# A change to a kernel

A Trainium2 kernel in raw Bass for eight cores. Each change is traced through the code before it is run; then its result is given, and at the end why.

## The inputs

From the reference program:

~~~python
D_MODEL = 1024
BATCH = 8
SEQ = 4096
DEPTH = 1
GRID_W = 64
CTX_LEN = 256
D_SSD = D_MODEL
SSD_HEADDIM = 64
SSD_HEADS = D_SSD // SSD_HEADDIM
SSD_GROUPS = 4
SSD_HEADS_PER_GROUP = SSD_HEADS // SSD_GROUPS
SSD_STATE = 128
CONV_W = 5
CHUNK = 128
CONV_DIM = D_SSD + 2 * SSD_GROUPS * SSD_STATE
D_FOURIER = D_MODEL // 2
FOURIER_GROUPS = 4
FOURIER_CH = D_FOURIER // FOURIER_GROUPS
D_MIX = D_SSD + D_FOURIER
D_PROJ = D_SSD + CONV_DIM + 2 * SSD_HEADS + D_FOURIER
N_EXPERT_GROUPS = 4
EXPERTS_PER_GROUP = 8
N_EXPERTS = N_EXPERT_GROUPS * EXPERTS_PER_GROUP
TOP_K_INNER = 2
D_EXPERT = D_MODEL // 2
EXPERT_BLOCK = 128
EPS = 1e-6
def setup_inputs(seed: int = 0) -> dict:
    key = jax.random.key(seed)
    ks = jax.random.split(key, 26)
    f32 = jnp.float32
    def nrm(k, shape, scale):
        return jax.random.normal(k, shape, f32) * scale
    def gain(k, shape):
        return 1.0 + 0.05 * jax.random.normal(k, shape, f32)
    dt0 = jnp.exp(jax.random.uniform(ks[10], (DEPTH, 2, SSD_HEADS), f32,
                                     math.log(1e-3), math.log(1e-1)))
    dt_bias = dt0 + jnp.log(-jnp.expm1(-dt0))
    a_log = jnp.log(jax.random.uniform(ks[11], (DEPTH, 2, SSD_HEADS), f32, 1.0, 16.0))
    return {
        'x': nrm(ks[0], (BATCH, SEQ, D_MODEL), 1.0),
        'c': nrm(ks[1], (BATCH, D_MODEL), 1.0),
        'ctx': nrm(ks[2], (BATCH, CTX_LEN, D_MODEL), 1.0),
        'c_ctx': nrm(ks[3], (D_MODEL,), 1.0),
        'w_mod': nrm(ks[4], (DEPTH, D_MODEL, 6 * D_MODEL), D_MODEL ** -0.5),
        'b_mod': nrm(ks[5], (DEPTH, 6 * D_MODEL), 0.02),
        'norm1': gain(ks[6], (DEPTH, D_MODEL)),
        'w_in': nrm(ks[7], (DEPTH, D_MODEL, D_PROJ), D_MODEL ** -0.5),
        'conv_w': nrm(ks[8], (DEPTH, CONV_W, CONV_DIM), CONV_W ** -0.5),
        'conv_b': nrm(ks[9], (DEPTH, CONV_DIM), 0.02),
        'dt_bias': dt_bias,
        'a_log': a_log,
        'd_skip': gain(ks[12], (DEPTH, SSD_HEADS)),
        'ssd_norm': gain(ks[13], (DEPTH, D_SSD)),
        'w_four': nrm(ks[14], (DEPTH, FOURIER_GROUPS, FOURIER_CH, FOURIER_CH), FOURIER_CH ** -0.5),
        'w_out': nrm(ks[15], (DEPTH, D_MIX, D_MODEL), D_MIX ** -0.5),
        'norm2': gain(ks[16], (DEPTH, D_MODEL)),
        'w_rg': nrm(ks[17], (DEPTH, D_MODEL, N_EXPERT_GROUPS), D_MODEL ** -0.5),
        'b_rg': nrm(ks[18], (DEPTH, N_EXPERT_GROUPS), 0.01),
        'w_re': nrm(ks[19], (DEPTH, N_EXPERT_GROUPS, D_MODEL, EXPERTS_PER_GROUP), D_MODEL ** -0.5),
        'b_re': nrm(ks[20], (DEPTH, N_EXPERT_GROUPS, EXPERTS_PER_GROUP), 0.01),
        'w_eg': nrm(ks[21], (DEPTH, N_EXPERTS, D_MODEL, D_EXPERT), D_MODEL ** -0.5),
        'w_eu': nrm(ks[22], (DEPTH, N_EXPERTS, D_MODEL, D_EXPERT), D_MODEL ** -0.5),
        'w_ed': nrm(ks[23], (DEPTH, N_EXPERTS, D_EXPERT, D_MODEL), D_EXPERT ** -0.5),
        'final_norm': gain(ks[24], (D_MODEL,)),
    }
~~~

## The kernel

This version passes the check below. Parts that the changes do not touch are left out, as marked.

~~~python
import contextlib
import numpy as np
import ml_dtypes
import concourse.bass as bass
import concourse.mybir as mybir
from concourse.bass_utils import run_bass_kernel_spmd
F32 = mybir.dt.float32
BF16 = mybir.dt.bfloat16
ALU = mybir.AluOpType
AF = mybir.ActivationFunctionType
AX = mybir.AxisListType
D = 1024
KC = 8
# ... lines 14 to 16 left out
NT = T // 128
# ... lines 18 to 20 left out
def _consts():
# ... lines 22 to 32 left out
    c["cs"] = np.concatenate([np.cos(ang), -np.sin(ang)], axis=1).astype(np.float32).astype(ml_dtypes.bfloat16)
    n = (128 * np.arange(32)[None, :] + k[:, None]).astype(np.int64)
    kk = (512 * np.arange(8)[:, None] + np.arange(512)[None, :]).astype(np.int64)
    m = (n[None, :, :, None] * kk[:, None, None, :]) % 4096
    a = (2.0 * np.pi / 4096.0) * m.astype(np.float64)
    tab = np.stack([np.cos(a), np.sin(a)], axis=3)
    c["dft_tab"] = np.ascontiguousarray(tab.astype(np.float32).astype(ml_dtypes.bfloat16))
    return c
_CONSTS = None
def _get_consts():
    global _CONSTS
# ... lines 44 to 51 stand in the diff
PP_N1, PP_BMOD, PP_N2, PP_SN = 0, 8, 56, 64
ORTHO = 1.0 / float(np.sqrt(4096.0 * 128.0))
def build():
    nc = bass.Bass("TRN2", target_bir_lowering=False)
    def din(name, shape, dt=F32):
        return nc.dram_tensor(name, list(shape), dt, kind="ExternalInput").ap()
    def dtmp(name, shape, dt):
        return nc.dram_tensor(name, list(shape), dt).ap()
    x_d = din("x", [T, D])
    ctx_d = din("ctx", [TC, D])
    cvec_d = din("cvec", [128, KC, 2])
# ... lines 63 to 66 left out
    w_in_d = din("w_in", [D, DPROJ])
    cpar_d = din("cpar", [128, 16, 6])
    rbig_d = din("rbig", [128, 6, D])
    rp_d = din("rp", [128, 128])
    masks_d = din("masks", [128, 5, 128])
    w_four_d = din("w_four", [4, 128, 128])
    w_out_d = din("w_out", [1536, D])
    wr_d = din("wr", [128, KC, 36])
    w_eg_d = din("w_eg", [32, 128, KC, 512])
    w_eu_d = din("w_eu", [32, 128, KC, 512])
# ... lines 77 to 84 stand in the diff
    x1_s = dtmp("x1_s", [T, D], F32)
# ... lines 86 to 93 stand in the diff
    bt_s = dtmp("bt_s", [TA, 512], BF16)
    y_s = dtmp("y_s", [T, 1024], F32)
    yb_s = dtmp("yb_s", [T, 1024], F32)
    w_in_v = w_in_d.rearrange("(kc p) n -> p kc n", p=128)
    w_mod_v = w_mod_d.rearrange("(kc p) n -> p kc n", p=128)
    xs_v = xs_s.rearrange("(i p) c -> p i c", p=128)
# ... lines 100 to 107 stand in the diff
        return scope[0].enter_context(nc.sbuf_tensor("sb_" + name, list(shape), dt))
    def sem(name):
        return stk.enter_context(nc.semaphore(name))
    @contextlib.contextmanager
    def region():
        prev = scope[0]
        with contextlib.ExitStack() as inner:
            scope[0] = inner
            yield
        scope[0] = prev
    with stk, nc.Block() as block:
        banks = [stk.enter_context(nc.psum_tensor("ps_bank%d" % i, [128, 512], F32)) for i in range(8)]
        psm, pst, psA = banks[0], banks[1:3], banks[3:7]
        ident_f = sb("ident_f", [128, 128])
        ident_b = sb("ident_b", [128, 128], BF16)
# ... lines 123 to 137 left out
        with region():
# ... lines 139 to 168 left out
            with region():
# ... lines 170 to 173 left out
                cbm = [[sb("cbm%d_%d" % (c, i), [128, 128], BF16) for i in range(2)] for c in range(4)]
                Rb = [[sb("Rb%d_%d" % (c, i), [128, 512]) for i in range(2)] for c in range(4)]
                Eb = [sb("Eb%d" % c, [128, 512]) for c in range(4)]
                MTb = [[sb("MTb%d_%d" % (c, i), [128, 512], BF16) for i in range(2)] for c in range(4)]
                tmpb = [[sb("tmpb%d_%d" % (c, i), [128, 256]) for i in range(2)] for c in range(4)]
                yout = [[sb("yout%d_%d" % (c, i), [128, 256]) for i in range(2)] for c in range(4)]
                xdb = [[sb("xdb%d_%d" % (c, i), [128, 256], BF16) for i in range(2)] for c in range(4)]
                xddb = [[sb("xddb%d_%d" % (c, i), [128, 256], BF16) for i in range(2)] for c in range(4)]
                h32 = [sb("h32_%d" % c, [128, 256]) for c in range(4)]
                h16 = [sb("h16_%d" % c, [128, 256], BF16) for c in range(4)]
# ... lines 184 to 190 stand in the diff
            with region():
                wz = sb("wz", [128, KC, 1024], BF16)
# ... lines 193 to 226 left out
            Asum = sb("Asum", [128, NT * 32])
            rank = sb("rank", [128, NT, 32])
# ... lines 229 to 254 stand in the diff
            yb2 = [sb("yb2_%d" % i, [128, D]) for i in range(NF)]
            x1f = [sb("x1f%d" % i, [128, D]) for i in range(NF)]
# ... lines 257 to 272 left out
        def mod_sp(sp):
            sp.dma_start(out=ident_f[:, :], in_=ident_f_d[:, :]).then_inc(d_const, 16)
            sp.dma_start(out=ident_b[:, :], in_=ident_b_d[:, :]).then_inc(d_const, 16)
# ... lines 276 to 283 left out
        def mod_act(act):
            act.wait_ge(d_const, 64)
            act.activation(out=svec[:, :, :], in_=cvec[:, :, :], func=AF.Silu).then_inc(s_silu, 1)
# ... lines 287 to 290 left out
        def mod_pe(pe):
            pe.wait_ge(s_silu, 1)
            for blk in range(12):
                b = wm[blk % 2]
                pe.wait_ge(d_wm[blk % 2], 16 * (blk // 2 + 1))
                if blk >= 4:
# ... lines 297 to 300 left out
                    for kc in range(KC):
                        mm = pe.matmul(banks[1 + blk % 2][:, :], lhsT=svb[:, kc, :], rhs=b[:, kc, :], start=(kc == 0), stop=(kc == KC - 1))
                    mm.then_inc(s_modg, 1)
                for j in range(4):
                    cj = blk * 4 + j
                    for kc in range(KC):
                        mm = pe.matmul(psm[:, cj * 2:cj * 2 + 2], lhsT=b[:, kc, j * 128:(j + 1) * 128], rhs=svec[:, kc, :],
                                       start=(kc == 0), stop=(kc == KC - 1))
                mm.then_inc(s_modc, 1)
        def mod_dve(dve):
            dve.wait_ge(s_silu, 1)
            dve.wait_ge(s_svb, 1)
            dve.tensor_copy(out=svb[:, :, :], in_=svec[:, :, 0:1].to_broadcast([128, KC, 128])).then_inc(s_svb, 1)
            dve.wait_ge(d_rbig, 32)
            for blk in range(4, 12):
                gi, hb = GI[blk], blk % 2
                dve.wait_ge(s_modg, blk - 3)
                dve.tensor_tensor(out=g12[:, gi, hb * 512:(hb + 1) * 512], in0=banks[1 + hb][:, :],
                                  in1=rbig[:, gi, hb * 512:(hb + 1) * 512], op=ALU.add).then_inc(s_g12, 1)
            dve.wait_ge(s_modc, 12)
            dve.tensor_tensor(out=modT[:, :, :], in0=psm[:, 0:96].rearrange("p (c two) -> p c two", two=2),
                              in1=pp[:, PP_BMOD:PP_BMOD + 48].unsqueeze(2).to_broadcast([128, 48, 2]), op=ALU.add).then_inc(s_g12, 1)
            dve.wait_ge(s_g12, 9)
            dve.scalar_tensor_tensor(out=scA[:, :, :], in0=modT[:, 8:16, :], scalar=1.0,
# ... lines 325 to 331 stand in the diff
            return ctx_d[i * 128:(i + 1) * 128, :] if i < 2 else x_d[(i - 2) * 128:(i - 1) * 128, :]
        def norm1_sp(sp):
# ... lines 334 to 357 left out
        def norm1_pe(pe):
            for i in range(NTA):
                ptb = pst[i % 2][:, :].bitcast(BF16)
# ... lines 361 to 363 left out
                for kc in range(KC):
                    mm = pe.transpose(ptb[:, kc * 128:(kc + 1) * 128], xn[i % 2][:, kc * 128:(kc + 1) * 128], ident_b[:, :])
                mm.then_inc(s_ut_tr, 1)
        def norm1_dve(dve):
            dve.wait_ge(s_rs, 1)
            dve.reciprocal(out=rs[:, :], in_=rs[:, :]).then_inc(s_rs, 1)
            for i in range(NTA):
                which = 1 if i < 2 else 0
                dve.wait_ge(s_ut_tr, i + 1)
                if i >= 2:
                    dve.wait_ge(s_uT, i - 1)
# ... lines 375 to 382 stand in the diff
                pool.tensor_tensor(out=uT[:, :, i * 128:(i + 1) * 128], in0=utmp[i % 2][:, :, :],
                                   in1=modT[:, 0:8, which:which + 1].to_broadcast([128, KC, 128]), op=ALU.add).then_inc(s_uT, 1)
# ... lines 385 to 389 left out
        d_cast = [sem("d_cast%d" % i) for i in range(4)]
        s_pre0, s_cmm, s_cev, s_tap, s_silu2 = sem("s_pre0"), sem("s_cmm"), sem("s_cev"), sem("s_tap"), sem("s_silu2")
# ... lines 392 to 398 stand in the diff
            for n in range(first, min(last, 96)):
                if n >= 4:
                    pool.wait_ge(d_cast[n % 4], 16 * (n // 4))
                pool.dma_start(out=cast_list[n][0], in_=cast_list[n][1]).then_inc(d_cast[n % 4], 16)
# ... lines 403 to 406 left out
        def conv_sp(sp):
# ... lines 408 to 410 left out
            for cc in range(16):
# ... lines 412 to 414 left out
                if cc < 12:
                    sp.wait_ge(s_ctk, 5 * cc + 5)
                    dst = xs_v[:, :, cc * 128:(cc + 1) * 128] if cc < 8 else bt_v[:, :, (cc - 8) * 128:(cc - 7) * 128]
                    sp.dma_start(out=dst, in_=tokb[:, :, :]).then_inc(d_tokb, 16)
# ... lines 419 to 435 left out
        def conv_pe(pe):
            for cc in range(16):
# ... lines 438 to 440 left out
                for tb in range(9):
# ... lines 442 to 445 left out
                    for kc in range(KC):
                        mm = pe.matmul(psA[g % 4][:, 0:n], lhsT=wb[:, kc, j * 128:(j + 1) * 128], rhs=uT[:, kc, tok0:tok0 + n],
                                       start=(kc == 0), stop=(kc == KC - 1))
                    mm.then_inc(s_cmm, 1)
                if cc < 12:
                    pe.wait_ge(s_silu2, 2 * cc + 2)
                    for gi in range(5):
# ... lines 453 to 455 left out
                        ptb = pst[q % 2][:, :].bitcast(BF16)
                        for i in range(8 * gi, min(8 * gi + 8, NTA)):
                            mm = pe.transpose(ptb[:, (i % 8) * 128:(i % 8 + 1) * 128], post[cc % 2][:, i * 128:(i + 1) * 128], ident_b[:, :])
# ... lines 459 to 461 left out
            for c3 in range(3):
                for i in range(16 * c3, min(16 * c3 + 16, NTA)):
                    for kc in range(KC):
                        mm = pe.matmul(psA[c3][:, (i % 16) * 32:(i % 16 + 1) * 32], lhsT=uT[:, kc, i * 128:(i + 1) * 128], rhs=wdt[:, kc, :],
# ... lines 466 to 476 left out
        def conv_act(act):
            act.wait_ge(s_pre0, 2)
            for cc in range(16):
# ... lines 480 to 482 left out
                for tb in range(9):
                    n, _, off = tb_span(tb)
# ... lines 485 to 555 left out
        def fproj_pe(pe):
            pe.wait_ge(d_wf, 16)
            for k in range(32):
# ... lines 559 to 562 left out
                for kc in range(KC):
                    mm = pe.matmul(psA[k % 4][:, :], lhsT=wf[:, kc, g * 128:(g + 1) * 128], rhs=uT[:, kc, tok0:tok0 + 512],
# ... lines 565 to 925 left out
        def out_pe(pe):
            pe.wait_ge(d_e2, 32)
            pe.wait_ge(d_e, 32)
            for n in range(NE):
# ... lines 930 to 947 left out
                for c in range(2):
# ... lines 949 to 951 left out
                    for kc in range(KC):
                        mm = pe.transpose(ptb[:, kc * 128:(kc + 1) * 128], yzb[c][:, kc * 128:(kc + 1) * 128], ident_b[:, :])
                    mm.then_inc(s_om[c], 1)
                for nb in range(2):
                    for c in range(2):
                        i = 2 * n + c
                        pe.wait_ge(s_ov[c], ov(n, V_CAT))
                        for k in range(12):
                            lh = catT[c][:, k, :] if k < 8 else four_sb[:, k - 8, i * 128:(i + 1) * 128]
                            mm = pe.matmul(banks[4 * c + 1 + nb][:, :], lhsT=lh, rhs=wout[:, k, nb * 512:(nb + 1) * 512], start=(k == 0), stop=(k == 11))
                        mm.then_inc(s_om[c], 1)
                for h2 in range(2):
                    for c in range(2):
                        pe.wait_ge(s_op[c], op_(n, P_H))
                        for k4 in range(4):
                            kc = 4 * h2 + k4
                            mm = pe.transpose(banks[4 * c + 1 + h2][:, k4 * 128:(k4 + 1) * 128], hn[c][:, kc * 128:(kc + 1) * 128], ident_f[:, :])
                        mm.then_inc(s_om[c], 1)
                for c in range(2):
                    pe.wait_ge(s_oa[c], oa(n, A_HT))
                    pe.wait_ge(s_ov[c], ov(n, V_HT))
                    for kc in range(KC):
                        mm = pe.matmul(banks[4 * c + 3][:, 0:36], lhsT=hT32[c][:, kc, :], rhs=wr[:, kc, :], start=(kc == 0), stop=(kc == KC - 1))
# ... lines 975 to 1058 left out
        s_rt = sem("s_rt")
# ... lines 1060 to 1069 left out
        def route_dve(dve):
# ... lines 1071 to 1083 left out
            dve.tensor_tensor(out=r_le[:, :, :, :], in0=lgall[:, :, 4:36].rearrange("p t (g x) -> p t g x", x=8),
                              in1=rp[:, 84:116].rearrange("p (g x) -> p g x", x=8).unsqueeze(1).to_broadcast([128, NT, 4, 8]), op=ALU.add).then_inc(s_rt, 1)
            dve.wait_ge(s_rt, 8)
            dve.tensor_tensor(out=r_le[:, :, :, :], in0=r_le[:, :, :, :], in1=r_oh[:, :, :].unsqueeze(3).to_broadcast([128, NT, 4, 8]), op=ALU.mult).then_inc(s_rt, 1)
            dve.wait_ge(s_rt, 9)
            dve.tensor_reduce(out=r_sel[:, :, :], in_=r_le[:, :, :, :].rearrange("p t g x -> p t x g"), axis=AX.X, op=ALU.add).then_inc(s_rt, 1)
            dve.wait_ge(s_rt, 10)
            dve.tensor_reduce(out=r_m1[:, :], in_=r_sel[:, :, :], axis=AX.X, op=ALU.max).then_inc(s_rt, 1)
            dve.wait_ge(s_rt, 11)
            dve.tensor_tensor(out=r_o1[:, :, :], in0=r_sel[:, :, :], in1=bc(r_m1[:, :], 8), op=ALU.is_equal).then_inc(s_rt, 1)
            dve.wait_ge(s_rt, 12)
            dve.scalar_tensor_tensor(out=r_s2[:, :, :], in0=r_o1[:, :, :], scalar=-1.0e30, in1=r_sel[:, :, :], op0=ALU.mult, op1=ALU.add).then_inc(s_rt, 1)
            dve.wait_ge(s_rt, 13)
            dve.tensor_reduce(out=r_m2[:, :], in_=r_s2[:, :, :], axis=AX.X, op=ALU.max).then_inc(s_rt, 1)
            dve.wait_ge(s_rt, 14)
            dve.tensor_tensor(out=r_o2[:, :, :], in0=r_s2[:, :, :], in1=bc(r_m2[:, :], 8), op=ALU.is_equal).then_inc(s_rt, 1)
            dve.tensor_tensor(out=r_e2[:, :], in0=r_m2[:, :], in1=r_m1[:, :], op=ALU.subtract).then_inc(s_rt, 1)
            dve.wait_ge(s_rt, 17)
            dve.tensor_scalar(out=gates[:, 0, :], in0=r_e2[:, :], scalar1=1.0, scalar2=None, op0=ALU.add).then_inc(s_rt, 1)
# ... lines 1103 to 1105 left out
            dve.tensor_tensor(out=gates[:, 0, :], in0=gates[:, 0, :], in1=r_sg[:, :], op=ALU.mult).then_inc(s_rt, 1)
            dve.wait_ge(s_rt, 20)
            dve.tensor_tensor(out=gates[:, 1, :], in0=gates[:, 0, :], in1=r_e2[:, :], op=ALU.mult).then_inc(s_rt, 1)
            for j, o in enumerate((r_o1, r_o2)):
                dve.tensor_tensor(out=gx(OH[j]), in0=o[:, :, :].unsqueeze(2).to_broadcast([128, NT, 4, 8]),
                                  in1=r_oh[:, :, :].unsqueeze(3).to_broadcast([128, NT, 4, 8]), op=ALU.mult).then_inc(s_rt, 1)
            dve.wait_ge(s_rt, 23)
            dve.tensor_tensor(out=Asum[:, :], in0=OH[0][:, :, :].rearrange("p t e -> p (t e)"), in1=OH[1][:, :, :].rearrange("p t e -> p (t e)"),
                              op=ALU.add).then_inc(s_rt, 1)
# ... lines 1115 to 1119 left out
            for ti in range(1, NT):
                dve.wait_ge(s_rt, 32 + ti)
                dve.tensor_tensor(out=PTb[:, ti, :], in0=PTb[:, ti - 1, :], in1=TTb[:, ti - 1, :], op=ALU.add).then_inc(s_rt, 1)
            dve.wait_ge(s_rt, 64)
# ... lines 1124 to 1131 stand in the diff
            for ex in range(1, 32):
                dve.wait_ge(s_rt, 68 + ex)
                dve.tensor_tensor(out=sblk[:, ex:ex + 1], in0=sblk[:, ex - 1:ex], in1=nblk[:, ex - 1:ex], op=ALU.add).then_inc(s_rt, 1)
            dve.wait_ge(s_rt, 100)
# ... lines 1136 to 1307 stand in the diff
        d_fnb, s_fv, s_fp, s_fa = sem("d_fnb"), sem("s_fv"), sem("s_fp"), sem("s_fa")
        def final_sp(sp):
# ... lines 1310 to 1322 left out
        def final_pool(pool):
            def gather(m):
                for j, t in enumerate((ya, yb2)):
                    pool.indirect_dma_start(out=t[m % NF][:, :], out_offset=None, in_=y_sorted[:, :],
                                            in_offset=bass.IndirectOffsetOnAxis(ap=sloti[:, j, m:m + 1], axis=0)).then_inc(d_ya[m % NF], 16)
            for m in range(NF - 1):
                gather(m)
            for i in range(NT):
# ... lines 1331 to 1337 left out
                pool.tensor_tensor(out=o1[:, :], in0=o1[:, :], in1=g12[:, 1, :], op=ALU.mult).then_inc(s_fp, 1)
                pool.wait_ge(s_fp, 2 * i + 1)
                pool.wait_ge(d_x1f[i % NF], 16 * (i // NF + 1))
                pool.tensor_tensor(out=o1[:, :], in0=o1[:, :], in1=x1f[i % NF][:, :], op=ALU.add).then_inc(s_fp, 1)
        def final_act(act):
            for i in range(NT):
                par = i % 2
                act.wait_ge(s_fp, 2 * i + 2)
                if i >= 2:
                    act.wait_ge(d_out[par], 16 * (i // 2))
# ... lines 1348 to 1352 left out
        def final_dve(dve):
            dve.wait_ge(d_fnb, 16)
            for i in range(NT):
                q, par = i % NF, i % 2
# ... lines 1357 to 1479 left out
def _prep_inputs(inputs, b):
# ... lines 1481 to 1517 left out
    wr = np.concatenate([g("w_rg")[0], g("w_re")[0].transpose(1, 0, 2).reshape(D, 32)], axis=1)
    m["wr"] = np.ascontiguousarray(wr.reshape(KC, 128, 36).transpose(1, 0, 2))
# ... lines 1520 to 1531 stand in the diff
    m["masks"] = np.ascontiguousarray(np.stack([c["m_le"], c["m_gt"], c["m_ge"], c["m_lt"], c["ones"]], axis=1))
    m["ident_f"] = c["ident_f"]
    m["ident_b"] = c["ident_b"]
    return m
def kernel(**inputs):
# ... lines 1537 to 1539 left out
    return np.stack([r["out"] for r in res.results], axis=0)
~~~

## The check

Each version is built for the chip and then run in the instruction-level simulator with its race detector on. The run must end, and the outputs must be finite and agree with the reference within bounds. A version can fail by a data race, a semaphore race, a deadlock, NaN or inf, wrong values, a read of memory that it has not written, or a refusal by the build. The simulator fills memory that was never written with NaN and refuses most reads of bytes that still belong to an earlier tile. The race detector takes semaphore waits and drains, with what follows from them, as order. Queue order serves between TensorE's matmuls and transposes, except in the row-tile case below; on another engine it does not order a compute instruction's write after an earlier compute instruction's read, whatever the distance. It also counts as data races, when nothing orders them, two engines on one PSUM bank and 32-partition quadrant, reads included; two matmuls from different row tiles of one tiling mode into one bank and quadrant; and two Pool instructions in which different Q7 cores both read or both write the same 16 partitions, the cores being counted from each operand's start partition. A wait on an engine's compute instruction covers its earlier compute instructions. Most reads of SBUF or PSUM bytes last written under another tensor's name are refused, padding included.

## Change 1, to the kernel above

~~~diff
--- before.py
+++ after.py
@@ -44,8 +44,11 @@
     if _CONSTS is None:
         _CONSTS = _consts()
     return _CONSTS
-BS = 512
-NB = 48
+BS = 128
+NB = 96
+NSTR = 4
+NPS = NB // NSTR
+SKIP = 8192.0
 NDT = NTA * 32
 I32 = mybir.dt.int32
 RP_DTB, RP_ALOG, RP_DSKIP = 0, 32, 64
@@ -77,8 +80,7 @@
     w_ed_d = din("w_ed", [32, 128, 4, D])
     cs_d = din("cs", [128, 256], BF16)
     dft_d = din("dft_tab", [8, 128, 32, 2, 512], BF16)
-    hc_d = din("hc", [128, 128])
-    zeros_d = din("zeros", [2048, D], BF16)
+    hc_d = din("hc", [128, 136])
     out_d = nc.dram_tensor("out", [T, D], F32, kind="ExternalOutput").ap()
     f_s = dtmp("f_s", [4, 128, T], BF16)
     four_s = dtmp("four_s", [4, 128, T], BF16)
@@ -86,8 +88,7 @@
     h_s = dtmp("h_s", [T, D], BF16)
     hs_sorted = dtmp("hs_sorted", [NB * BS, D], BF16)
     y_sorted = dtmp("y_sorted", [NB * BS, D], F32)
-    wgs = dtmp("wgs", [32 * 128, 4096], BF16)
-    wus = dtmp("wus", [32 * 128, 4096], BF16)
+    wgu = dtmp("wgu", [32 * 128, 8192], BF16)
     wds = dtmp("wds", [32 * 128, 4096], BF16)
     bc_s = dtmp("bc_s", [8, 128, TA], BF16)
     xs_s = dtmp("xs_s", [TA, 1024], BF16)
@@ -100,8 +101,6 @@
     bt_v = bt_s.rearrange("(i p) c -> p i c", p=128)
     four_v = four_s.rearrange("g p t -> p g t")
     y_v = [y_s.rearrange("(i p) c -> p i c", p=128), yb_s.rearrange("(i p) c -> p i c", p=128)]
-    hs_v = hs_sorted.rearrange("(b s p) d -> b p s d", s=4, p=128)
-    ys_v = y_sorted.rearrange("(b s p) d -> b p s d", s=4, p=128)
     stk = contextlib.ExitStack()
     scope = [stk]
     def sb(name, shape, dt=F32):
@@ -184,7 +183,7 @@
         gates = sb("gates", [128, 2, NT])
         sloti = sb("sloti", [128, 2, NT], I32)
         widx = sb("widx", [128, NB], I32)
-        hc = sb("hc", [128, 128])
+        hc = sb("hc", [128, 136])
         masksE = sb("masksE", [128, 2, 128])
         with region():
             lgall = sb("lgall", [128, NT, 36])
@@ -229,26 +228,26 @@
             TTb = sb("TTb", [128, NT, 32])
             PTb = sb("PTb", [128, NT, 32])
             cnt = sb("cnt", [128, 32])
-            cmpj = sb("cmpj", [128, 32, 16])
+            cmpj = sb("cmpj", [128, 32, 32])
             nblk = sb("nblk", [128, 32])
             sblk = sb("sblk", [128, 32])
             eblk = sb("eblk", [128, 32])
             cmpb = sb("cmpb", [128, NB, 32])
             ebf = sb("ebf", [128, NB])
+            same = sb("same", [128, NB])
             tmpr = sb("tmpr", [128, NT, 32])
             slotf = sb("slotf", [128, 2, NT])
-        NH = 4
+        NH, NY = 4, 4
         with region():
             hsb = [sb("hsb%d" % i, [128, D], BF16) for i in range(NH)]
-        with region():
-            Wg = [[sb("Wg%d_%d" % (c, i), [128, KC * 512], BF16) for i in range(2)] for c in range(2)]
-            Wu = [[sb("Wu%d_%d" % (c, i), [128, KC * 512], BF16) for i in range(2)] for c in range(2)]
-            Wd = [[sb("Wd%d_%d" % (c, i), [128, 4 * D], BF16) for i in range(2)] for c in range(2)]
-            hsblk = [[sb("hsblk%d_%d" % (c, i), [128, 4, D], BF16) for i in range(2)] for c in range(2)]
-            hTblk = [sb("hTblk%d" % c, [128, KC, BS], BF16) for c in range(2)]
-            actT = [sb("actT%d" % c, [128, 4, BS], BF16) for c in range(2)]
-            sgb = [[sb("sgb%d_%d" % (c, i), [128, 512]) for i in range(2)] for c in range(2)]
-            yblk = [[sb("yblk%d_%d" % (c, i), [128, D]) for i in range(2)] for c in range(2)]
+            Wgu = [sb("Wgu%d" % s, [128, 2 * KC * 512], BF16) for s in range(NSTR)]
+            Wd = [sb("Wd%d" % s, [128, 4 * D], BF16) for s in range(NSTR)]
+            hsblk = [sb("hsblk%d" % i, [128, D], BF16) for i in range(NH)]
+            hTb = [sb("hTx%d" % i, [128, KC, 128], BF16) for i in range(2)]
+            sgb = [sb("sgb%d" % i, [128, 512]) for i in range(2)]
+            actb = [sb("actb%d" % i, [128, 512], BF16) for i in range(2)]
+            actT = [sb("actT%d" % i, [128, 4, 128], BF16) for i in range(2)]
+            yblk = [sb("yblk%d" % i, [128, D]) for i in range(NY)]
         NF = 3
         with region():
             ya = [sb("ya%d" % i, [128, D]) for i in range(NF)]
@@ -325,7 +324,6 @@
                                      in1=pp[:, PP_N1:PP_N1 + 8].unsqueeze(2).to_broadcast([128, KC, 2]), op0=ALU.add, op1=ALU.mult)
             dve.scalar_tensor_tensor(out=g12[:, 3, :], in0=g12[:, 3, :], scalar=1.0, in1=rbig[:, 4, :], op0=ALU.add, op1=ALU.mult)
             dve.scalar_tensor_tensor(out=scB[:, :], in0=modT[:, 32:40, 0], scalar=1.0, in1=pp[:, PP_N2:PP_N2 + 8], op0=ALU.add, op1=ALU.mult)
-        d_zero = sem("d_zero")
         d_x = [sem("d_x%d" % i) for i in range(3)]
         s_sq, s_rs, s_xn, s_ut_tr, s_utm, s_uT = sem("s_sq"), sem("s_rs"), sem("s_xn"), sem("s_ut_tr"), sem("s_utm"), sem("s_uT")
         def xsrc(i):
@@ -375,8 +373,6 @@
                 dve.tensor_tensor(out=utmp[i % 2][:, :, :], in0=pst[i % 2][:, :].bitcast(BF16).rearrange("p (k t) -> p k t", k=KC),
                                   in1=scA[:, :, which:which + 1].to_broadcast([128, KC, 128]), op=ALU.mult).then_inc(s_utm, 1)
         def norm1_pool(pool):
-            for b in range(12):
-                pool.dma_start(out=hs_sorted[b * 2048:(b + 1) * 2048, :], in_=zeros_d[:, :]).then_inc(d_zero, 16)
             for i in range(NTA):
                 which = 1 if i < 2 else 0
                 pool.wait_ge(s_utm, i + 1)
@@ -392,7 +388,7 @@
         s_ctr, s_ctk, s_dtm, s_dtv, s_dta = sem("s_ctr"), sem("s_ctk"), sem("s_dtm"), sem("s_dtv"), sem("s_dta")
         CL = TA + 4
         cast_list = []
-        for src, dst in ((w_eg_d, wgs), (w_eu_d, wus), (w_ed_d, wds)):
+        for src, dst in ((w_eg_d, wgu[:, 0:4096]), (w_eu_d, wgu[:, 4096:8192]), (w_ed_d, wds)):
             for ex in range(32):
                 cast_list.append((dst[ex * 128:(ex + 1) * 128, :], src.rearrange("e p k f -> e p (k f)")[ex]))
         def cast_weights(pool, first, last):
@@ -1124,8 +1120,8 @@
             dve.tensor_tensor(out=cnt[:, :], in0=PTb[:, NT - 1, :], in1=TTb[:, NT - 1, :], op=ALU.add).then_inc(s_rt, 1)
             dve.tensor_tensor(out=rank[:, :, :], in0=rank[:, :, :], in1=PTb[:, :, :], op=ALU.add).then_inc(s_rt, 1)
             dve.wait_ge(s_rt, 65)
-            dve.tensor_tensor(out=cmpj[:, :, :], in0=cnt[:, :].unsqueeze(2).to_broadcast([128, 32, 16]),
-                              in1=hc[:, 0:16].unsqueeze(1).to_broadcast([128, 32, 16]), op=ALU.is_gt).then_inc(s_rt, 1)
+            dve.tensor_tensor(out=cmpj[:, :, :], in0=cnt[:, :].unsqueeze(2).to_broadcast([128, 32, 32]),
+                              in1=hc[:, 0:32].unsqueeze(1).to_broadcast([128, 32, 32]), op=ALU.is_gt).then_inc(s_rt, 1)
             dve.wait_ge(s_rt, 67)
             dve.tensor_reduce(out=nblk[:, :], in_=cmpj[:, :, :], axis=AX.X, op=ALU.add).then_inc(s_rt, 1)
             dve.memset(sblk[:, 0:1], 0.0).then_inc(s_rt, 1)
@@ -1136,172 +1132,193 @@
             dve.tensor_tensor(out=eblk[:, :], in0=sblk[:, :], in1=nblk[:, :], op=ALU.add).then_inc(s_rt, 1)
             dve.wait_ge(s_rt, 101)
             dve.tensor_tensor(out=cmpb[:, :, :], in0=eblk[:, :].unsqueeze(1).to_broadcast([128, NB, 32]),
-                              in1=hc[:, 16:16 + NB].unsqueeze(2).to_broadcast([128, NB, 32]), op=ALU.is_le).then_inc(s_rt, 1)
+                              in1=hc[:, 32:32 + NB].unsqueeze(2).to_broadcast([128, NB, 32]), op=ALU.is_le).then_inc(s_rt, 1)
             dve.wait_ge(s_rt, 102)
             dve.tensor_reduce(out=ebf[:, :], in_=cmpb[:, :, :], axis=AX.X, op=ALU.add).then_inc(s_rt, 1)
             dve.wait_ge(s_rt, 103)
             dve.tensor_scalar(out=ebf[:, :], in0=ebf[:, :], scalar1=31.0, scalar2=128.0, op0=ALU.min, op1=ALU.mult).then_inc(s_rt, 1)
             dve.wait_ge(s_rt, 104)
-            dve.tensor_tensor(out=ebf[:, :], in0=ebf[:, :], in1=hc[:, 80:81].to_broadcast([128, NB]), op=ALU.add).then_inc(s_rt, 1)
+            dve.tensor_tensor(out=same[:, 1:NB], in0=ebf[:, 1:NB], in1=ebf[:, 0:NB - 1], op=ALU.is_equal).then_inc(s_rt, 1)
             dve.wait_ge(s_rt, 105)
+            dve.memset(same[:, 0:NB:NPS], 0.0).then_inc(s_rt, 1)
+            dve.tensor_tensor(out=ebf[:, :], in0=ebf[:, :], in1=hc[:, 128:129].to_broadcast([128, NB]), op=ALU.add).then_inc(s_rt, 1)
+            dve.wait_ge(s_rt, 107)
+            dve.scalar_tensor_tensor(out=ebf[:, :], in0=same[:, :], scalar=SKIP, in1=ebf[:, :], op0=ALU.mult, op1=ALU.add).then_inc(s_rt, 1)
+            dve.wait_ge(s_rt, 108)
             dve.tensor_copy(out=widx[:, :], in_=ebf[:, :]).then_inc(s_rt, 1)
             dve.tensor_scalar(out=sblk[:, :], in0=sblk[:, :], scalar1=float(BS), scalar2=None, op0=ALU.mult).then_inc(s_rt, 1)
-            dve.wait_ge(s_rt, 107)
+            dve.wait_ge(s_rt, 110)
             dve.tensor_tensor(out=rank[:, :, :], in0=rank[:, :, :], in1=sblk[:, :].unsqueeze(1).to_broadcast([128, NT, 32]), op=ALU.add).then_inc(s_rt, 1)
             for j in range(2):
-                dve.wait_ge(s_rt, 108 + 2 * j)
+                dve.wait_ge(s_rt, 111 + 2 * j)
                 dve.tensor_tensor(out=tmpr[:, :, :], in0=rank[:, :, :], in1=OH[j][:, :, :], op=ALU.mult).then_inc(s_rt, 1)
-                dve.wait_ge(s_rt, 109 + 2 * j)
+                dve.wait_ge(s_rt, 112 + 2 * j)
                 dve.tensor_reduce(out=slotf[:, j, :], in_=tmpr[:, :, :], axis=AX.X, op=ALU.add).then_inc(s_rt, 1)
-            dve.wait_ge(s_rt, 112)
+            dve.wait_ge(s_rt, 115)
             dve.tensor_copy(out=sloti[:, 0, :], in_=slotf[:, 0, :])
             dve.tensor_copy(out=sloti[:, 1, :], in_=slotf[:, 1, :])
         d_hs = [sem("d_hs%d" % i) for i in range(NH)]
         d_sc = [sem("d_sc%d" % i) for i in range(NH)]
+        d_wgu = [sem("d_wgu%d" % s) for s in range(NSTR)]
+        d_wd = [sem("d_wd%d" % s) for s in range(NSTR)]
+        blk_of = lambda t: (t % NSTR) * NPS + t // NSTR
+        last_w = nc.gpsimd.alloc_register("last_w")
+        def gather_w(pool, t, wt, src, done):
+            b = blk_of(t)
+            pool.indirect_dma_start(out=wt[t % NSTR][:, :], out_offset=None, in_=src[:, :],
+                                    in_offset=bass.IndirectOffsetOnAxis(ap=widx[:, b:b + 1], axis=0),
+                                    bounds_check=last_w, oob_is_err=False).then_inc(done[t % NSTR], 16)
         def sort_sp(sp):
             for i in range(NT):
                 if i >= NH:
                     sp.wait_ge(d_sc[i % NH], 32 * (i // NH))
                 sp.dma_start(out=hsb[i % NH][:, :], in_=h_s[i * 128:(i + 1) * 128, :]).then_inc(d_hs[i % NH], 16)
         def sort_pool(pool):
-            pool.wait_ge(d_zero, 192)
+            pool.reg_mov(last_w, 32 * 128 - 1)
             for i in range(NT):
                 pool.wait_ge(d_hs[i % NH], 16 * (i // NH + 1))
                 for j in range(2):
                     pool.indirect_dma_start(out=hs_sorted[:, :], out_offset=bass.IndirectOffsetOnAxis(ap=sloti[:, j, i:i + 1], axis=0),
                                             in_=hsb[i % NH][:, :], in_offset=None).then_inc(d_sc[i % NH], 16)
+            for i in range(4):
+                pool.wait_ge(d_cast[i], 16 * 24)
+            for t in range(NSTR):
+                gather_w(pool, t, Wgu, wgu, d_wgu)
+                gather_w(pool, t, Wd, wds, d_wd)
             for i in range(NH):
                 pool.wait_ge(d_sc[i], 32 * (NT // NH))
-        d_w = [[sem("d_w%d_%d" % (c, i)) for i in range(2)] for c in range(2)]
-        d_hb = [[sem("d_hb%d_%d" % (c, i)) for i in range(2)] for c in range(2)]
-        d_yb = [[sem("d_yb%d_%d" % (c, i)) for i in range(2)] for c in range(2)]
-        s_xm = [sem("s_xm%d" % c) for c in range(2)]
-        s_xa = [sem("s_xa%d" % c) for c in range(2)]
-        s_xv = [sem("s_xv%d" % c) for c in range(2)]
-        NX = NB // 2
-        xm_t = lambda n, j: 20 * n + j + 1
-        xm_g = lambda n, fc: 20 * n + 4 + 2 * fc + 1
-        xm_u = lambda n, fc: 20 * n + 4 + 2 * fc + 2
-        xm_d = lambda n, k: 20 * n + 12 + k + 1
-        xe_t = lambda n, j: 10 * n + j // 2 + 1
-        xe_f = lambda n, fc: 10 * n + 2 + fc + 1
-        xe_y = lambda n, s: 10 * n + 6 + s + 1
+        d_hb = [sem("d_hb%d" % i) for i in range(NH)]
+        d_yb = [sem("d_yb%d" % i) for i in range(NY)]
+        s_xhm, s_xg, s_xu, s_xam, s_xd = sem("s_xhm"), sem("s_xg"), sem("s_xu"), sem("s_xam"), sem("s_xd")
+        s_xha, s_xhv, s_xsg, s_xact, s_xat, s_xya, s_xyv = (sem("s_xha"), sem("s_xhv"), sem("s_xsg"), sem("s_xact"), sem("s_xat"),
+                                                            sem("s_xya"), sem("s_xyv"))
+        ph, pa, pg, pu, pd = banks[0], banks[1], banks[2:4], banks[4:6], banks[6:8]
+        phb, pab = ph[:, :].bitcast(BF16), pa[:, :].bitcast(BF16)
         def expert_pool(pool):
-            for i in range(4):
-                pool.wait_ge(d_cast[i], 16 * 24)
-            for n in range(NX):
-                for c in range(2):
-                    b, par = 2 * n + c, n % 2
-                    if n >= 2:
-                        pool.wait_ge(s_xm[c], xm_d(n - 2, 7))
-                    for wt, src in ((Wg, wgs), (Wu, wus), (Wd, wds)):
-                        pool.indirect_dma_start(out=wt[c][par][:, :], out_offset=None, in_=src[:, :],
-                                                in_offset=bass.IndirectOffsetOnAxis(ap=widx[:, b:b + 1], axis=0)).then_inc(d_w[c][par], 16)
+            for t in range(NSTR, NB):
+                pool.wait_ge(s_xu, t - NSTR + 1)
+                gather_w(pool, t, Wgu, wgu, d_wgu)
+                if t >= NSTR + 1:
+                    pool.wait_ge(s_xd, t - NSTR)
+                    gather_w(pool, t - 1, Wd, wds, d_wd)
+            pool.wait_ge(s_xd, NB - NSTR)
+            gather_w(pool, NB - 1, Wd, wds, d_wd)
+            for s in range(NSTR):
+                pool.wait_ge(d_wgu[s], 16 * NPS)
+                pool.wait_ge(d_wd[s], 16 * NPS)
         def expert_sp(sp):
-            for c in range(2):
-                sp.dma_start(out=hsblk[c][0][:, :, :], in_=hs_v[c]).then_inc(d_hb[c][0], 16)
-            for n in range(NX):
-                for c in range(2):
-                    if n + 1 < NX:
-                        if n >= 1:
-                            sp.wait_ge(s_xm[c], xm_t(n - 1, 3))
-                        sp.dma_start(out=hsblk[c][(n + 1) % 2][:, :, :], in_=hs_v[2 * (n + 1) + c]).then_inc(d_hb[c][(n + 1) % 2], 16)
-                for s_ in range(4):
-                    for c in range(2):
-                        sp.wait_ge(s_xa[c], xe_y(n, s_))
-                        sp.wait_ge(s_xv[c], xe_y(n, s_))
-                        sp.dma_start(out=ys_v[2 * n + c][:, s_, :], in_=yblk[c][s_ % 2][:, :]).then_inc(d_yb[c][s_ % 2], 16)
-            for c in range(2):
-                for i in range(2):
-                    sp.wait_ge(d_yb[c][i], 32 * NX)
+            def load(t):
+                if t >= NH:
+                    sp.wait_ge(s_xhm, t - NH + 1)
+                b = blk_of(t)
+                sp.dma_start(out=hsblk[t % NH][:, :], in_=hs_sorted[b * BS:(b + 1) * BS, :]).then_inc(d_hb[t % NH], 16)
+            for t in range(NH):
+                load(t)
+            for t in range(NB):
+                if t + NH < NB:
+                    load(t + NH)
+                b = blk_of(t)
+                sp.wait_ge(s_xya, t + 1)
+                sp.wait_ge(s_xyv, t + 1)
+                sp.dma_start(out=y_sorted[b * BS:(b + 1) * BS, :], in_=yblk[t % NY][:, :]).then_inc(d_yb[t % NY], 16)
+            for i in range(NY):
+                sp.wait_ge(d_yb[i], 16 * (NB // NY))
         def expert_pe(pe):
-            for n in range(NX):
-                par = n % 2
-                for j2 in range(4):
-                    for c in range(2):
-                        if j2 == 0:
-                            pe.wait_ge(d_hb[c][par], 16 * (n // 2 + 1))
-                        if n:
-                            if j2 % 2 == 0:
-                                pe.wait_ge(s_xa[c], xe_y(n - 1, 2 + j2 // 2))
-                            else:
-                                pe.wait_ge(s_xv[c], xe_y(n - 1, 2 + j2 // 2))
-                        ptb = banks[4 * c + j2][:, :].bitcast(BF16)
-                        for kk in range(2):
-                            kc = 2 * j2 + kk
-                            for s_ in range(4):
-                                mm = pe.transpose(ptb[:, kk * 512 + s_ * 128:kk * 512 + (s_ + 1) * 128],
-                                                  hsblk[c][par][:, s_, kc * 128:(kc + 1) * 128], ident_b[:, :])
-                        mm.then_inc(s_xm[c], 1)
+            def turn_rows(t):
+                pe.wait_ge(d_hb[t % NH], 16 * (t // NH + 1))
+                if t >= 1:
+                    pe.wait_ge(s_xha, t)
+                    pe.wait_ge(s_xhv, t)
+                for kc in range(KC):
+                    mm = pe.transpose(phb[:, kc * 128:(kc + 1) * 128], hsblk[t % NH][:, kc * 128:(kc + 1) * 128], ident_b[:, :])
+                mm.then_inc(s_xhm, 1)
+            def gate_up(t):
+                pe.wait_ge(d_wgu[t % NSTR], 16 * (t // NSTR + 1))
+                pe.wait_ge(s_xha, t + 1)
+                pe.wait_ge(s_xhv, t + 1)
+                if t >= 2:
+                    pe.wait_ge(s_xact, t - 1)
+                for dst, off, done in ((pg[t % 2], 0, s_xg), (pu[t % 2], KC * 512, s_xu)):
+                    for kc in range(KC):
+                        mm = pe.matmul(dst[:, :], lhsT=hTb[t % 2][:, kc, :], rhs=Wgu[t % NSTR][:, off + kc * 512:off + (kc + 1) * 512],
+                                       start=(kc == 0), stop=(kc == KC - 1))
+                    mm.then_inc(done, 1)
+            def turn_act(t):
+                pe.wait_ge(s_xact, t + 1)
+                if t >= 1:
+                    pe.wait_ge(s_xat, t)
                 for fc in range(4):
-                    for c in range(2):
-                        if fc == 0:
-                            pe.wait_ge(d_w[c][par], 48 * (n // 2 + 1))
-                            pe.wait_ge(s_xa[c], xe_t(n, 2))
-                            pe.wait_ge(s_xv[c], xe_t(n, 3))
-                        if fc >= 2:
-                            pe.wait_ge(s_xa[c], xe_f(n, fc - 2))
-                        for kc in range(KC):
-                            mm = pe.matmul(banks[4 * c + fc % 2][:, :], lhsT=Wg[c][par][:, kc * 512 + fc * 128:kc * 512 + (fc + 1) * 128],
-                                           rhs=hTblk[c][:, kc, :], start=(kc == 0), stop=(kc == KC - 1))
-                        mm.then_inc(s_xm[c], 1)
-                    for c in range(2):
-                        if fc >= 2:
-                            pe.wait_ge(s_xv[c], xe_f(n, fc - 2))
-                        for kc in range(KC):
-                            mm = pe.matmul(banks[4 * c + 2 + fc % 2][:, :], lhsT=Wu[c][par][:, kc * 512 + fc * 128:kc * 512 + (fc + 1) * 128],
-                                           rhs=hTblk[c][:, kc, :], start=(kc == 0), stop=(kc == KC - 1))
-                        mm.then_inc(s_xm[c], 1)
-                for s_ in range(4):
-                    for nb in range(2):
-                        for c in range(2):
-                            k = 2 * s_ + nb
-                            pe.wait_ge(s_xv[c], xe_f(n, 3))
-                            if k >= 4:
-                                pe.wait_ge(s_xa[c] if nb == 0 else s_xv[c], xe_y(n, s_ - 2))
-                            for fc in range(4):
-                                mm = pe.matmul(banks[4 * c + k % 4][:, :], lhsT=actT[c][:, fc, s_ * 128:(s_ + 1) * 128],
-                                               rhs=Wd[c][par][:, fc * D + nb * 512:fc * D + (nb + 1) * 512], start=(fc == 0), stop=(fc == 3))
-                            mm.then_inc(s_xm[c], 1)
+                    mm = pe.transpose(pab[:, fc * 128:(fc + 1) * 128], actb[t % 2][:, fc * 128:(fc + 1) * 128], ident_b[:, :])
+                mm.then_inc(s_xam, 1)
+            def down(t):
+                pe.wait_ge(d_wd[t % NSTR], 16 * (t // NSTR + 1))
+                pe.wait_ge(s_xat, t + 1)
+                if t >= 1:
+                    pe.wait_ge(s_xya, t)
+                    pe.wait_ge(s_xyv, t)
+                for nb in range(2):
+                    for fc in range(4):
+                        mm = pe.matmul(pd[nb][:, :], lhsT=actT[t % 2][:, fc, :], rhs=Wd[t % NSTR][:, fc * D + nb * 512:fc * D + (nb + 1) * 512],
+                                       start=(fc == 0), stop=(fc == 3))
+                mm.then_inc(s_xd, 1)
+            turn_rows(0)
+            for t in range(NB):
+                gate_up(t)
+                if t + 1 < NB:
+                    turn_rows(t + 1)
+                if t >= 1:
+                    down(t - 1)
+                turn_act(t)
+            down(NB - 1)
         def expert_act(act):
-            for n in range(NX):
-                for j2 in (0, 2):
-                    for c in range(2):
-                        act.wait_ge(s_xm[c], xm_t(n, j2))
-                        act.copy(out=hTblk[c][:, 2 * j2:2 * j2 + 2, :],
-                                 in_=banks[4 * c + j2][:, :].bitcast(BF16).rearrange("p (k t) -> p k t", k=2)).then_inc(s_xa[c], 1)
-                for fc in range(4):
-                    for c in range(2):
-                        act.wait_ge(s_xm[c], xm_g(n, fc))
-                        if fc >= 2:
-                            act.wait_ge(s_xv[c], xe_f(n, fc - 2))
-                        act.activation(out=sgb[c][fc % 2][:, :], in_=banks[4 * c + fc % 2][:, :], func=AF.Silu).then_inc(s_xa[c], 1)
-                for s_ in range(4):
-                    for c in range(2):
-                        act.wait_ge(s_xm[c], xm_d(n, 2 * s_))
-                        done = 2 * n + s_ // 2
-                        if done:
-                            act.wait_ge(d_yb[c][s_ % 2], 16 * done)
-                        act.copy(out=yblk[c][s_ % 2][:, 0:512], in_=banks[4 * c + (2 * s_) % 4][:, :]).then_inc(s_xa[c], 1)
+            def rows_a(t):
+                act.wait_ge(s_xhm, t + 1)
+                if t >= 2:
+                    act.wait_ge(s_xu, t - 1)
+                act.copy(out=hTb[t % 2][:, 0:4, :], in_=phb[:, 0:512].rearrange("p (k t) -> p k t", k=4)).then_inc(s_xha, 1)
+            def result_a(t):
+                act.wait_ge(s_xd, t + 1)
+                if t >= NY:
+                    act.wait_ge(d_yb[t % NY], 16 * (t // NY))
+                act.copy(out=yblk[t % NY][:, 0:512], in_=pd[0][:, :]).then_inc(s_xya, 1)
+            rows_a(0)
+            for t in range(NB):
+                act.wait_ge(s_xg, t + 1)
+                if t >= 2:
+                    act.wait_ge(s_xact, t - 1)
+                act.activation(out=sgb[t % 2][:, :], in_=pg[t % 2][:, :], func=AF.Silu).then_inc(s_xsg, 1)
+                if t + 1 < NB:
+                    rows_a(t + 1)
+                if t >= 1:
+                    result_a(t - 1)
+            result_a(NB - 1)
         def expert_dve(dve):
-            for n in range(NX):
-                for j2 in (1, 3):
-                    for c in range(2):
-                        dve.wait_ge(s_xm[c], xm_t(n, j2))
-                        dve.tensor_copy(out=hTblk[c][:, 2 * j2:2 * j2 + 2, :],
-                                        in_=banks[4 * c + j2][:, :].bitcast(BF16).rearrange("p (k t) -> p k t", k=2)).then_inc(s_xv[c], 1)
-                for fc in range(4):
-                    for c in range(2):
-                        dve.wait_ge(s_xm[c], xm_u(n, fc))
-                        dve.wait_ge(s_xa[c], xe_f(n, fc))
-                        dve.tensor_tensor(out=actT[c][:, fc, :], in0=banks[4 * c + 2 + fc % 2][:, :], in1=sgb[c][fc % 2][:, :], op=ALU.mult).then_inc(s_xv[c], 1)
-                for s_ in range(4):
-                    for c in range(2):
-                        dve.wait_ge(s_xm[c], xm_d(n, 2 * s_ + 1))
-                        done = 2 * n + s_ // 2
-                        if done:
-                            dve.wait_ge(d_yb[c][s_ % 2], 16 * done)
-                        dve.tensor_copy(out=yblk[c][s_ % 2][:, 512:1024], in_=banks[4 * c + (2 * s_ + 1) % 4][:, :]).then_inc(s_xv[c], 1)
+            def rows_v(t):
+                dve.wait_ge(s_xhm, t + 1)
+                if t >= 2:
+                    dve.wait_ge(s_xu, t - 1)
+                dve.tensor_copy(out=hTb[t % 2][:, 4:8, :], in_=phb[:, 512:1024].rearrange("p (k t) -> p k t", k=4)).then_inc(s_xhv, 1)
+            def result_v(t):
+                dve.wait_ge(s_xd, t + 1)
+                if t >= NY:
+                    dve.wait_ge(d_yb[t % NY], 16 * (t // NY))
+                dve.tensor_copy(out=yblk[t % NY][:, 512:1024], in_=pd[1][:, :]).then_inc(s_xyv, 1)
+            rows_v(0)
+            for t in range(NB):
+                dve.wait_ge(s_xu, t + 1)
+                dve.wait_ge(s_xsg, t + 1)
+                if t >= 2:
+                    dve.wait_ge(s_xam, t - 1)
+                dve.tensor_tensor(out=actb[t % 2][:, :], in0=pu[t % 2][:, :], in1=sgb[t % 2][:, :], op=ALU.mult).then_inc(s_xact, 1)
+                if t + 1 < NB:
+                    rows_v(t + 1)
+                if t >= 1:
+                    result_v(t - 1)
+                dve.wait_ge(s_xam, t + 1)
+                if t >= 2:
+                    dve.wait_ge(s_xd, t - 1)
+                dve.tensor_copy(out=actT[t % 2][:, :, :], in_=pab[:, 0:512].rearrange("p (k t) -> p k t", k=4)).then_inc(s_xat, 1)
+            result_v(NB - 1)
         d_ya = [sem("d_ya%d" % i) for i in range(NF)]
         d_x1f = [sem("d_x1f%d" % i) for i in range(NF)]
         d_out = [sem("d_out%d" % i) for i in range(2)]
@@ -1520,12 +1537,11 @@
     m["w_eg"] = np.ascontiguousarray(g("w_eg")[0].reshape(32, KC, 128, 512).transpose(0, 2, 1, 3))
     m["w_eu"] = np.ascontiguousarray(g("w_eu")[0].reshape(32, KC, 128, 512).transpose(0, 2, 1, 3))
     m["w_ed"] = np.ascontiguousarray(g("w_ed")[0].reshape(32, 4, 128, D).transpose(0, 2, 1, 3))
-    hc = np.zeros((128, 128), np.float32)
-    hc[:, 0:16] = (512.0 * np.arange(16))[None, :]
-    hc[:, 16:64] = np.arange(48, dtype=np.float32)[None, :]
-    hc[:, 80] = np.arange(128, dtype=np.float32)
+    hc = np.zeros((128, 136), np.float32)
+    hc[:, 0:32] = (128.0 * np.arange(32))[None, :]
+    hc[:, 32:128] = np.arange(96, dtype=np.float32)[None, :]
+    hc[:, 128] = np.arange(128, dtype=np.float32)
     m["hc"] = hc
-    m["zeros"] = np.zeros((2048, D), dtype=ml_dtypes.bfloat16)
     m["cs"] = c["cs"]
     m["dft_tab"] = c["dft_tab"]
     m["rp"] = rp
~~~

### Trace

1. Hunks in order.
 - Constants: BS 512→128, NB 48→96; NSTR 4, NPS 24, SKIP 8192.
 - DRAM: hc becomes [128,136], `zeros` goes, and `wgs`/`wus` merge into `wgu` [4096,8192]. The views hs_v and ys_v go.
 - SBUF: cmpj [128,32,32], `same` [128,96], and new Wgu, Wd, hsblk, hTb, sgb, actb, actT, yblk in the hsb region.
 - norm1_pool: d_zero and the 12 zero fills of `hs_sorted` go.
 - cast_list: destinations are column halves of `wgu`.
 - route_dve: s_rt renumbered from 105, with skip logic.
 - sort_pool: cast waits and the weight gathers of the first four turns.
 - Expert functions: rewritten over banks 0 to 7 with new semaphores.
 - _prep_inputs: hc refilled, zeros dropped.

2. s_rt counts. The min/mult brings 104. `same[:, 1:NB]` is_equal waits 104 and gives 105. After `wait_ge(s_rt, 105)` the memset gives 106 and the add into `ebf` gives 107. The scalar_tensor_tensor waits 107 and gives 108. The copy and `sblk` give 109 and 110, and `rank` waits 110 and gives 111. For j=0: waits 111, 112, ending at 113. For j=1: waits 113, 114, ending at 115, which is what the last wait asks. The in-place `ebf` add follows the is_equal read through wait 105. Closed.

3. Block counts. 4096 tokens times two choices is 8192 rows, and sum of ceil(cnt/128) is at most 64+32 = 96 = NB. `hc[:, 0:32]` holds 0,128,..,3968, enough for a count of 4096. `hc[:, 32:128]` is 0..95 and column 128 is the partition number. Closed.

4. Could a skipped gather leave a slot unloaded? `blk_of(t) = (t % 4)*24 + t//4`, so slot s walks blocks 24s to 24s+23. `same[:, 0:NB:NPS]` zeroes blocks 0, 24, 48, 72, so each slot's first gather is in range (at most 31*128+127 = 4095 = last_w). A repeat has index at least 8192 and is skipped, and the slot already holds that expert. Closed by the strided memset.

5. Weight reuse. At t=4 Pool waits s_xu≥1, meaning up(0) and the earlier gate(0) on PE have finished, then refills Wgu[0]. At t=5 it waits s_xd≥1 and refills Wd[0] for block turn 4. A middle trip, t=50: s_xu≥47 covers turn 46 in the same slot 2; s_xd≥46 covers down(45), the previous user of Wd slot 1 for turn 49. Last: s_xd≥92 covers down(91) for turn 95, slot 3. PE waits the full earlier count before using a slot, so no two gathers share one semaphore in flight. Casts: 96/4 = 24 per semaphore, matching `16 * 24`. Closed.

6. Layouts. Wgu row: gate in columns 0..4095, up in 4096..8191, matching `off` 0 and KC*512. gate_up gives [tokens, 512] from lhsT `hTb[:, kc, :]`; turn_act restores [f, tokens]; down uses `fc * D + nb * 512`. Each matmul output is 512 fp32, one bank. Space falls in the expert region: old 176 KiB, new about 132 KiB plus hsb 8. Closed.

7. Semaphore cycles. PE order: rows(0), gate_up(0), rows(1), act(0), gate_up(1), rows(2), down(0), act(1). rows(1) needs rows_a(0) and rows_v(0), both issued first on their engines. act(0) needs xact 1 from DVE's trip 0, before DVE waits anything from act(0). At trip t, down(t-1) needs xat t from DVE trip t-1, whose newest waits on PE are gate_up(t-1), rows(t), down(t-2) and act(t-1), all issued at PE trip t-1. DVE's tail `result_v(95)` needs down(95), which needs xat 96, done before it. SP's load(t+4) needs rows(t), which does not depend on store t. No cycle.

8. PSUM banks in the expert phase. `ph = banks[0]` and `phb = ph[:, :].bitcast(BF16)`, so phb is 1024 bf16 columns = 2048 bytes, exactly one bank. turn_rows writes its eight transposes there and `mm.then_inc(s_xhm, 1)`. Readers: ACT `rows_a`: `in_=phb[:, 0:512]`; DVE `rows_v`: `in_=phb[:, 512:1024]`. Question: is one ordered behind the other?

9. First trip, t=0. ACT: `act.wait_ge(s_xhm, 1)`, copy, inc s_xha. DVE: `dve.wait_ge(s_xhm, 1)`, tensor_copy, inc s_xhv. Neither waits on the other's semaphore, and both are released by the same increment. For t=50, ACT waits s_xhm≥51 and s_xu≥49, DVE the same two. Nothing on DVE waits s_xha, and nothing on ACT waits s_xhv. ACT may have issued silu(t-1) and DVE the multiply beforehand, but the multiply's wait on s_xsg orders only silu(t-1), which comes before rows_a(t) on ACT. So the two reads of bank 0, all four quadrants, are unordered on all 96 turns. Disjoint columns do not help: the Trainium skill's PSUM page states that ScalarE-read against VectorE-read on one bank and quadrant raises the collision error even at disjoint columns. The check counts reads included. For the row copies the removed code put ACT on banks 4c and 4c+2 and DVE on 4c+1 and 4c+3, one engine per bank; having ACT and DVE read halves of one bank lost that split.

10. Other banks. `pg` is read only by ACT, `pu` and `pab` only by DVE, `pd[0]` by ACT and `pd[1]` by DVE. PE refills ph after both s_xha and s_xhv, pg/pu after s_xact≥t-1 (which follows silu through s_xsg), pab after s_xat, pd after s_xya and s_xyv. No further conflict. hTb reuse: s_xu≥t-1 covers turn t-2. actb: s_xam≥t-1. actT: s_xd≥t-1. yblk: d_yb 16*(t//4). All close.

11. The zero fill. Scatter writes only the 8192 used rows of the 12288 in `hs_sorted`, while `load(t)` reads all 96 blocks. Who writes the padding rows? After the change, nobody printed does: the removed `d_zero` DMAs were the writers. Those rows arrive as NaN in hsblk, pass through transpose, gate, up and down in their own token rows, and land in `y_sorted` rows that `sloti` never gathers. Outputs may stay clean if transposes only move data, yet it is an unwritten read and NaN on the way. This is a second real fault candidate; whether the DRAM read is refused at the DMA or only seen as NaN is not settled by printed lines.

12. Ranking. The ACT and DVE reads of bank 0 are unordered from the first expert turn, on every schedule and with any routing. The padding read is also nearly certain, for routed counts are rarely multiples of 128, and the loads of blocks 0, 24, 48, 72 precede the first bank conflict if one of them is partial. How the check treats it is less certain. The forecast is a data race: the PSUM bank conflict between `rows_a` and `rows_v` on `banks[0]`, with the unwritten rows of `hs_sorted` as the alternative.

Verdict before the run: it fails with a data race (chance of passing: 4 in 100).

### Result

The version produced NaN or inf.

~~~text
NonfiniteError: hs_sorted has 67584 nan elements, 51.5625%
~~~

## Trying a fix

Step 11 found it: 67584 NaN elements at 51.5625% are 66 of 128 rows of 1024, one partly filled block of `hs_sorted`. The fill must return, as 6 times 2048 rows. Step 9's unordered reads of `banks[0]` need a wait too.

~~~diff
--- before.py
+++ after.py
@@ -82,4 +82,5 @@
     dft_d = din("dft_tab", [8, 128, 32, 2, 512], BF16)
     hc_d = din("hc", [128, 136])
+    zeros_d = din("zeros", [2048, D], BF16)
     out_d = nc.dram_tensor("out", [T, D], F32, kind="ExternalOutput").ap()
     f_s = dtmp("f_s", [4, 128, T], BF16)
@@ -325,4 +326,5 @@
             dve.scalar_tensor_tensor(out=g12[:, 3, :], in0=g12[:, 3, :], scalar=1.0, in1=rbig[:, 4, :], op0=ALU.add, op1=ALU.mult)
             dve.scalar_tensor_tensor(out=scB[:, :], in0=modT[:, 32:40, 0], scalar=1.0, in1=pp[:, PP_N2:PP_N2 + 8], op0=ALU.add, op1=ALU.mult)
+        d_zero = sem("d_zero")
         d_x = [sem("d_x%d" % i) for i in range(3)]
         s_sq, s_rs, s_xn, s_ut_tr, s_utm, s_uT = sem("s_sq"), sem("s_rs"), sem("s_xn"), sem("s_ut_tr"), sem("s_utm"), sem("s_uT")
@@ -374,4 +376,6 @@
                                   in1=scA[:, :, which:which + 1].to_broadcast([128, KC, 128]), op=ALU.mult).then_inc(s_utm, 1)
         def norm1_pool(pool):
+            for b in range(NB * BS // 2048):
+                pool.dma_start(out=hs_sorted[b * 2048:(b + 1) * 2048, :], in_=zeros_d[:, :]).then_inc(d_zero, 16)
             for i in range(NTA):
                 which = 1 if i < 2 else 0
@@ -1176,4 +1180,5 @@
         def sort_pool(pool):
             pool.reg_mov(last_w, 32 * 128 - 1)
+            pool.wait_ge(d_zero, 16 * (NB * BS // 2048))
             for i in range(NT):
                 pool.wait_ge(d_hs[i % NH], 16 * (i // NH + 1))
@@ -1296,4 +1301,5 @@
             def rows_v(t):
                 dve.wait_ge(s_xhm, t + 1)
+                dve.wait_ge(s_xha, t + 1)
                 if t >= 2:
                     dve.wait_ge(s_xu, t - 1)
@@ -1543,4 +1549,5 @@
     hc[:, 128] = np.arange(128, dtype=np.float32)
     m["hc"] = hc
+    m["zeros"] = np.zeros((2048, D), dtype=ml_dtypes.bfloat16)
     m["cs"] = c["cs"]
     m["dft_tab"] = c["dft_tab"]
~~~

Six fills cover all 12288 rows, and the wait for 96 on `d_zero` puts every scatter after them. `rows_v(t)` now follows `rows_a(t)`, and `rows_a(t+1)` follows `rows_v(t)` through PE. ACT reaches `rows_a(t+1)` after `silu(t)`, for which DVE has already waited, so no cycle arises. The new risks are one more semaphore and a fault in the skipped gathers or left-out phase joins that the early stop hid. Both look smaller than the two faults closed. Chance of passing: 85 in 100.

The patched version passed the check.

The run confirms that fill and bank wait together pass; it tested neither hunk alone, and the patched version was not run on a chip. The fill cures the unwritten read, and the wait puts `rows_v(t)` behind `rows_a(t)` on `banks[0]`. That gives up the overlap of the two copies, which one bank does not allow; letting one engine copy both halves would also serve. The rest of the change stays.

## Why change 1 failed

The rule is the check's own: memory that was never written holds NaN, and a read of it can fail the version. Before the change the loads of `hs_sorted` were protected by 12 fills (12 × 2048 = 24576 rows, all of the old `hs_sorted`) and by `pool.wait_ge(d_zero, 192)` ahead of the scatters.

Harm on a chip is unclear. The padding results go to `y_sorted` rows that `sloti` never names, but a non-finite leftover could spread across tokens if a transpose computes `in.T @ identity` arithmetically. The Trainium skill's TensorE page gives that formula, and its PSUM page says that transposes write the input dtype uncast.

The trace in hindsight. Step 11 found the cause, and step 12 ranked it second. Step 12 argued that "routed counts are rarely multiples of 128" and called the read only "nearly certain". Step 11's own numbers prove more: 12288 rows are loaded and 8192 written, so 4096 are unwritten under any routing. Full blocks everywhere would still leave 32 empty ones.

Step 11 left the checker's reaction unsettled, although the check says that unwritten memory is NaN and lists both NaN and a read of unwritten memory as failures. The message names `hs_sorted` itself, so the path through gate, up and down was not needed for the failure.

Step 12 noted that the first loads precede the first bank conflict if one of their blocks is partial, then forecast the bank conflict. `turn_rows(0)` waits `d_hb`, so the load of block 0 always comes before the reads of `banks[0]`; whether an early load takes in unwritten rows depends on the routing.

The unordered ACT and DVE reads of step 9 are a second fault by the check's rule and the skill's PSUM page, but no run reported them. The patched version closed them together with the fill, so its pass does not show what the fill alone would have left.

To carry over. When a change removes a buffer's initial fill, count the rows later writers cover against the rows every load reads; if padded blocks are loaded whole, the shortfall is an unwritten read whatever the routing, and it should be ranked by when that load runs.
